# A change to a kernel

A Trainium2 kernel in raw Bass. Each change is traced through the code before it is run; then its result is given, and at the end why.

## The inputs

From the reference program:

~~~python
D_MODEL = 1024
BATCH = 1
SEQ = 256
DEPTH = 2
N_META = 16
N_MIXERS = 2
N_A_LAYERS = (DEPTH + 1) // 2
N_B_LAYERS = DEPTH // 2
DA_HEADS = 8
DA_HEAD_DIM = D_MODEL // (2 * DA_HEADS)
DA_V_DIM = 2 * DA_HEAD_DIM
Q_BLOCK = 128
SUBLN_EPS = 1e-5
RW_HEAD_DIM = 64
RW_HEADS = D_MODEL // RW_HEAD_DIM
RW_DECAY_LORA = 64
RW_AAA_LORA = 64
RW_GATE_LORA = 160
RW_N_MIX = 6
RW_LNX_EPS = 64e-5
D_FF = 2816
N_EXPERTS = 8
TOP_K = 2
D_FF_EXPERT = 3584
LN_EPS = 1e-5
DEEPNORM_ALPHA = (2.0 * DEPTH) ** 0.25
DEEPNORM_BETA = (8.0 * DEPTH) ** -0.25
N_EVEN = (DEPTH + 1) // 2
N_ODD = DEPTH // 2
MLA_HEADS = 8
MLA_Q_RANK = 384
MLA_KV_RANK = 256
MLA_NOPE = 64
MLA_ROPE = 32
MLA_V = 64
MLA_QK = MLA_NOPE + MLA_ROPE
RET_HEADS = 8
RET_DK = 64
RET_DV = 64
RET_CHUNK = 128
RET_DECAY_BASE = 5.0
GLA_HEADS = 4
GLA_DK = 128
GLA_DV = 256
GLA_GATE_RANK = 16
GLA_TAU = 16.0
GLA_CHUNK = 64
CONV_W = 3
ROPE_THETA = 10000.0
EPS = 1e-6
EVEN_OUT = MLA_HEADS * MLA_V + RET_HEADS * RET_DV
def setup_inputs(seed=0):
    out = dict(first_inputs(seed))
    for name, value in second_inputs(seed + 1).items():
        if name != "x":
            out[name + "_2"] = value
    return out
def setup_inputs(seed=0):
    import zlib
    import numpy as np
    out = dict(_drawn_inputs(seed))
    spreads = {}
    factors = {'attn_lam_k2': 5.596,
     'attn_subln_g': 2.674,
     'rw_k_k': 3.286,
     'rw_lnx_g': 3.473,
     'rw_lnx_b': 3.015,
     'mla_q_norm_2': 8.0,
     'mla_kv_norm_2': 8.0,
     'mla_q_head_norm_2': 8.0,
     'mla_k_head_norm_2': 8.0,
     'ret_out_norm_2': 18.808,
     'mix_norm_odd_2': 2.926,
     'gla_b_gate_fwd_2': 3.871,
     'gla_b_gate_bwd_2': 3.927,
     'gla_out_norm_2': 19.209,
     'ffn_conv_b_2': 13.97,
     'ffn_norm_2': 8.0}
    for name, (base, spread) in spreads.items():
        noise = np.random.default_rng([zlib.crc32(name.encode()), seed]).standard_normal(out[name].shape)
        drawn = base * np.exp(spread * noise) if base else spread * noise
        out[name] = __import__('jax').numpy.asarray(drawn.astype(out[name].dtype))
    for name, factor in factors.items():
        out[name] = (out[name] * factor).astype(out[name].dtype)
    return out
~~~

## The kernel

This version passes the check below. Parts that the changes do not touch are left out, as marked.

~~~python
import numpy as np
import concourse.bass as bass
from concourse import mybir
from contextlib import ExitStack, nullcontext
D, T0, T1, C = 1024, 272, 256, 56
FF, FE, NE = 2816, 3584, 8
ALPHA = float(4.0 ** 0.25)
LAM_INIT = 0.8 - 0.6 * float(np.exp(0.0))
BW = 3072
RING = 3
SLOTS = 2
PIECE = 1024
def tiles_of(name, get, nk, cols, wide=0):
    return [(name, get, nk, c0, cw, max(cw, wide)) for c0, cw in cols]
def cuts(n, w, c0=0):
# ... lines 16 to 89 left out
        for (name, get, nk, c0, cw, pw), x in b:
# ... lines 91 to 137 left out
    at, out = 0, {}
    for name, n, _ in items:
# ... lines 140 to 143 left out
    at, n = columns(items)
# ... lines 145 to 149 left out
def consts():
# ... lines 151 to 155 left out
    blk = ((p[:, None] // 64) == (p[None, :] // 64)).astype(f)
    i64, j64 = np.arange(64)[None, :], (p % 64)[:, None]
    c = [("ident", 128, lambda _: np.eye(128, dtype=f)),
         ("o1024", 128, full(1024)), ("o128", 128, full(128)), ("o256", 128, full(256)), ("o384", 128, full(384)),
         ("blk", 128, lambda _: blk), ("blk64", 128, lambda _: blk / f(64)),
         ("gm0", 64, lambda _: (j64 <= i64).astype(f)), ("gm1", 64, lambda _: (j64 > i64).astype(f))]
    for h in (16, 32):
        inv = (f(10000.0) ** (-np.arange(h, dtype=f) / f(h))).astype(f)
        c.append((f"inv{h}", h, lambda _, inv=inv: np.broadcast_to(inv[None], (128, len(inv)))))
    c.append(("centre", 128, lambda _: (np.eye(128) - blk / 64).astype(f)))
    head_of = (np.arange(30)[None, :] - 14 == p[:, None] // 64).astype(f)
    c.append(("heads64", 30, lambda _: head_of / f(64)))
    c.append(("s256", 7, lambda _: np.broadcast_to(((np.arange(7) == 3) / f(256)).astype(f)[None], (128, 7))))
    c.append(("before", 64, lambda _: np.broadcast_to((e8[None, :] < e8[:, None]).astype(f).reshape(1, 64), (128, 64))))
    c.append(("eps", 3, lambda _: np.broadcast_to(np.array([[1e-5, 1e-6, 64e-5]], f), (128, 3))))
    return c
def distances():
# ... lines 173 to 175 left out
        last = np.zeros((128, T0))
# ... lines 177 to 179 left out
    return [("negd", 4 * T0, lambda _: np.concatenate(far, axis=1).astype(f))]
def relatives():
    j2 = np.arange(256).reshape(2, 128).T
    rel = (np.arange(256)[None, None, :] - j2[:, :, None]).astype(np.float32)
    return [("relp", 512, lambda _: np.maximum(rel, 0).reshape(128, -1)),
            ("reln", 512, lambda _: np.maximum(-rel, 0).reshape(128, -1))]
def scan_consts():
    f = np.float32
# ... lines 188 to 194 stand in the diff
        c.append((f"lu{lv}", 64, lambda _, level=level: level(s, t).astype(f)))
        c.append((f"ld{lv}", 64, lambda _, level=level: level(t, s).astype(f)))
    at0 = np.ones(T0, f)
    at0[::C] = 0
    at1 = np.ones(T0, f)
    at1[[0, *range(T0 % C, T0, C)]] = 0
    for n, a in (("begin0", at0), ("begin1", at1)):
        c.append((n, T0, lambda _, a=a: np.broadcast_to(a[None], (128, T0))))
# ... lines 203 to 205 left out
def moe_consts():
    p = np.arange(128)
    f = np.float32
    return [("iota", 128, lambda _: np.broadcast_to(p.astype(f)[None], (128, 128))),
            ("lt", 128, lambda _: (p[:, None] < p[None, :]).astype(f)),
# ... lines 211 to 218 left out
        self.sem, self.n, self.at = sem, 0, {}
    def on(self, *key):
        self.n += 1
        if key:
            assert self.at.setdefault(key, self.n) == self.n, key
        return self.sem, 1
    def mark(self, *key):
        assert self.at.setdefault(key, self.n) == self.n, key
    def now(self):
        return self.sem, self.n
# ... lines 229 to 234 left out
    def wait_ge(self, *events):
        for sem, v in events:
            if v > self.past.get(id(sem), 0):
                self.eng.wait_ge(sem, v)
                self.past[id(sem)] = v
    def way(self):
        return Lane(self.eng, self.past)
class Counting:
# ... lines 243 to 245 left out
    tensor_copy = memset = tensor_reduce = reciprocal = copy_predicated = tensor_tensor_scan = step
# ... lines 247 to 255 left out
        self.at, self.gone = {}, {}
# ... lines 257 to 259 left out
    def take(self, key, n=1):
        b = self.turn
        if b % n or b + n > 8:
            b = -(-b // n) * n % 8
        self.turn = (b + n) % 8
        free = [ev for k in self.held[b:b + n] if k is not None for ev in self.gone.get(k, ())]
        self.held[b:b + n] = [key] * n
        self.at[key] = b
        return b, free
# ... lines 269 to 271 left out
def split_plan(blocks):
    flat = [(t, bi, x) for bi, (b, _) in enumerate(blocks) for t, x in b]
    high, low, slot, before = {}, {}, {}, {}
    at = {"next": 0, "piece": 0, "low": None, "ahead": True}
# ... lines 276 to 323 left out
def build(nc, x_d, ws_d, par_d, con_d, dis_d, scn_d, rel_d, ow_d, moe_d, pos_d, out_d):
# ... lines 325 to 328 left out
    with ctx:
# ... lines 330 to 339 left out
        AB = 8 * T0
        XW = AB + 112
        NL = 2 * SLOTS * BW + 4 * XW
# ... lines 343 to 348 left out
        scan_t = sb("scan_t", [128, NL])
# ... lines 350 to 360 left out
        ps_t = ctx.enter_context(nc.psum_tensor("ps", [128, 8, 512], fp32))
        PS = ps_t[:, :, :]
        def par(n):
            return par_t[:, pc[n][0]:pc[n][0] + pc[n][1]]
        def con(n):
            return con_t[:, cc[n][0]:cc[n][0] + cc[n][1]]
        def cut(t, off, *shape):
            n = int(np.prod(shape))
            assert off + n <= t.shape[1], (off, shape, t.shape)
            v = t[:, off:off + n]
            if len(shape) == 2:
                v = v.rearrange("p (a b) -> p a b", a=shape[0])
            if len(shape) == 3:
                v = v.rearrange("p (a b c) -> p a b c", a=shape[0], b=shape[1])
            return v
# ... lines 376 to 381 left out
        pe, dv, ac, po = (Signal(sem(f"s_{n}_done")) for n in ("pe", "dve", "act", "pool"))
        s_in = {n: sem(f"s_in_{n}") for n in ("x", "par", "con", "pos", "dis", "scn", "rel", "ow", "moe")}
# ... lines 384 to 390 left out
        psum = Banks()
# ... lines 392 to 395 left out
        flat, high_at, low_at, slot_of, slot_before = split_plan(blocks)
        tiles = {}
        for n, (t, _, _) in enumerate(flat):
# ... lines 399 to 498 left out
        def residual_pe(w, e, name, x, T, key, src, fill=None, each=0):
# ... lines 500 to 520 left out
        def layer_norm_dve(w, e, key, src, dst, small, T, x, then=None):
# ... lines 522 to 537 left out
        def layer_norm_act(w, e, key, src, dst, tmp, small, g, bb, x, *free, then=None):
# ... lines 539 to 542 left out
            e.activation(small, PS[:, psum[key, "var"], 0:small.shape[1]], ACT.Sqrt, bias=con("eps")[:, 0:1]).then_inc(*ac.on(key, "root"))
            psum.gone[key, "var"] = [ac.now()]
            for k in range(8):
                w.wait_ge(dv[key, "scaled", k])
                e.activation(dst[:, k, :], src[:, k, :], ACT.Identity, scale=par(g)[:, k:k + 1], bias=par(bb)[:, k:k + 1]).then_inc(*ac.on(key, "out", k))
# ... lines 548 to 590 left out
        X = cut(xt, 0, 8, T0)
# ... lines 592 to 620 left out
        def attention_pe(w, e):
# ... lines 622 to 674 left out
            for h in range(8):
                b, free = psum.take(("sub scale", h))
                w.wait_ge(*free, dv["sub scales"], IN_CON)
                e.matmul(PS[:, b, 0:T0], bc(con("ident")[0:8, h:h + 1], 128), a_small[0:8, :], start=True, stop=True).then_inc(*pe.on("sub scale", h))
# ... lines 679 to 681 left out
        def attention_dve(w, e):
            e.memset(PS, 0.0).then_inc(*dv.on("cleared"))
            for s in range(2):
                for v in (xh, xl):
                    e.memset(f32(v[s][:, AB:XW]), 0.0).then_inc(*dv.on())
# ... lines 687 to 722 left out
            def weigh(u):
                i = u % NB
                S, E, m = a_st[i], a_ex[i], a_sm[i]
# ... lines 726 to 731 left out
                e.scalar_tensor_tensor(out=S, in0=E[:, 1, :], scalar=m[:, 8:9], in1=E[:, 0, :], op0=MUL, op1=ADD).then_inc(*dv.on("weighed", u))
# ... lines 733 to 761 left out
        def attention_act(w, e):
# ... lines 763 to 773 left out
            for h in range(8):
                e.activation(slope[:, h, :], con("ident"), ACT.Copy, scale=-2.0 ** (-1 - h)).then_inc(*ac.on())
# ... lines 776 to 786 left out
            def turned(u):
                x, qi = UNITS[u]
                pt = PS[:, psum["turned", u], 0:384].rearrange("p (k q) -> p k q", k=3)
                dst = aP[x] if qi is None else aT[x % 2][:, :, 128 * qi:128 * qi + 128]
                w.wait_ge(pe["turned", u], *([pe["values", x - 2]] if qi is not None and x > 1 else []))
                e.activation(dst[:, 0:2, :], pt[:, 0:2, :], ACT.Copy).then_inc(*ac.on())
                e.activation(dst[0:16, 2, :], pt[0:16, 2, :], ACT.Copy).then_inc(*ac.on("turned", u))
                psum.gone["turned", u] = [ac.now()]
# ... lines 795 to 863 left out
        def ffn_dve(w, e):
# ... lines 865 to 867 left out
            e.tensor_tensor(own_share, own_share, par("mu10"), SUB).then_inc(*dv.on("own share"))
# ... lines 869 to 891 left out
        Rr, Kr, KK, Vr, Yb = (at(i * AB, 8, T0) for i in range(5))
# ... lines 893 to 896 left out
        CH = [(c0, min(C, T0 - c0)) for c0 in range(0, T0, C)]
# ... lines 898 to 958 left out
        def first_mix_dve(w, e, n):
            if 0 < n < 9:
                k = n - 1
                v, (m0, m1) = XS[:, k % 4, :], (par(f"mu{i}0")[:, k:k + 1] for i in range(2))
                w.wait_ge(ac["own share", k])
# ... lines 964 to 971 left out
        def first_mix_act(w, e, n):
            if n < 8:
                w.wait_ge(ac["ln01", "out", n], dv["own share"], *([dv["low", "mix0", n - 4]] if n > 3 else []))
                e.activation(XS[:, n % 4, :], X[:, n, :], ACT.Identity, scale=own_share[:, n:n + 1]).then_inc(*ac.on("own share", n))
# ... lines 976 to 1012 left out
        def project_act(w, e):
            first_mix_act(w, e, 8)
            w.wait_ge(*bar("ffn"))
            for m, dst in enumerate((Rr, Kr, Vr)):
# ... lines 1017 to 1050 left out
        sc, ns = columns(scan_consts())
        scn = cut(scan_t, 8 * 8 * T0, ns)
        def sn(name):
            return scn[:, sc[name][0]:sc[name][0] + sc[name][1]]
        ka_rest, ka_rest2 = (cut(scan_t, 8 * 8 * T0 + ns + 8 * i, 8) for i in range(2))
        ring_flat = ring[:, :, :].rearrange("p a b -> p (a b)")
# ... lines 1057 to 1073 stand in the diff
                self.x_level, self.y_level = ("lu", "ld") if n == 0 else ("ld", "lu")
                self.x_side, self.y_side = (1, 0) if n == 0 else (0, 1)
# ... lines 1076 to 1086 stand in the diff
            return slice(64 * (i % 4), 64 * (i % 4) + n)
        def side(v, lv, s):
            m = 2 ** lv
            if len(v.shape) == 2:
                return v.rearrange("q (b s m) -> q b s m", s=2, m=m)[:, :, s, :]
            return v.rearrange("q i (b s m) -> q i b s m", s=2, m=m)[:, :, :, s, :]
        def halves(v, lv):
            return v.rearrange("q (i b m) -> q i b m", i=8, m=2 ** lv)
        def spread(v, lv):
            return v.rearrange("q x (i t) -> q (x i) t", i=4)[:, :, 0:32].rearrange("q i (b m) -> q i b m", m=2 ** lv)
        def level_mask(name, lv, s, n=8):
            m = side(sn(f"{name}{lv}").bitcast(u32), lv, s)
            return m[:, None, :, :].broadcast_to([128, n, 32 // 2 ** lv, 2 ** lv])
        def eights(b, n=64):
            return PS[:, b:b + 2, 0:256].rearrange("q x (i t) -> q x i t", i=4)[:, :, :, 0:n]
        def pairs(v):
            return v.rearrange("q (x i) t -> q x i t", x=2)
        def fours(v, lv):
            return v.rearrange("q x (i b m) -> q x i b m", i=4, m=2 ** lv)
# ... lines 1106 to 1108 left out
        ow = cut(Kr.rearrange("p a t -> p (a t)"), 0, nw)
# ... lines 1110 to 1112 left out
        def streams(steps, bonus, late):
# ... lines 1114 to 1116 left out
                next(runs[0])
            for _ in range(PREPARE + 2):
                for g in runs:
                    next(g)
            runs.append(bonus())
            while runs:
# ... lines 1123 to 1128 stand in the diff
                d = dirs[n]
                for hf in range(2):
                    for name, src in (("w2", HW), ("a2", HA)):
                        for i in range(4):
                            b, free = psum.take((name, n, hf, i))
                            w.wait_ge(*free)
                            c = 128 * (4 * hf + i)
                            e.matmul(PS[:, b, 0:T0], sn(name)[64 * n:64 * n + 64, c:c + 128], src[64 * n:64 * n + 64, :], start=True, stop=True).then_inc(
# ... lines 1137 to 1142 left out
                for ci, c in enumerate(d.order):
                    u = (n, ci)
                    c0, cn = CH[c]
                    cs = slice(c0, c0 + cn)
                    for q in range(2):
                        b, free = psum.take(("G", *u, q), 2)
# ... lines 1149 to 1185 stand in the diff
                        if lv < 5:
# ... lines 1187 to 1211 stand in the diff
                    yield
# ... lines 1213 to 1219 stand in the diff
                        b, free = psum.take(("S", *u), 2)
                        w.wait_ge(*free)
# ... lines 1222 to 1251 stand in the diff
                for k in range(8):
                    for n in range(2):
                        b, free = psum.take(("out a", n, k))
                        w.wait_ge(*free)
                        e.matmul(PS[:, b, 0:T0], sn("a2")[64 * n:64 * n + 64, 128 * k:128 * k + 128], HA[64 * n:64 * n + 64, :], start=True, stop=True).then_inc(
                            *pe.on("out a", n, k))
# ... lines 1258 to 1275 left out
        def scan_act(w, e):
            w.wait_ge(IN_SCN, IN_PAR)
            def steps(n):
                d = dirs[n]
                for hf in range(2):
                    d0 = slice(4 * hf, 4 * hf + 4)
                    t1, t2, cum = d.t1[hf], d.t2[hf], d.AR[:, 0, d0, :]
                    for name, dst, bias in (("w2", t1, f"w0{n}"), ("a2", t2, f"a0{n}")):
# ... lines 1284 to 1288 left out
                        if name == "a2":
                            w.wait_ge(ac.now(), dv["k_a rest"])
                            for i in range(4):
                                k = 4 * hf + i
                                e.activation(d.BK[:, 1, k, :], t2[:, i, :], ACT.Identity, scale=par("k_a")[:, k:k + 1], bias=ka_rest[:, k:k + 1]).then_inc(*ac.on())
# ... lines 1294 to 1296 left out
                    e.activation(d.AR[:, 1, d0, :], cum, ACT.Exp, scale=lam_w).then_inc(*ac.on("decay", n, hf))
# ... lines 1298 to 1302 left out
                def identity(ci):
                    if ci < NC:
                        w.wait_ge(*([pe["N", n, ci - 1]] if ci else [dv["prepared", n, 1]]))
                        for v in (d.X, d.Y):
                            e.activation(v, sn("id2")[:, None, :].broadcast_to([128, 8, 64]), ACT.Copy).then_inc(*ac.on())
                        ac.mark("identity", n, ci)
                identity(0)
                for ci, c in enumerate(d.order):
# ... lines 1311 to 1323 stand in the diff
                        w.wait_ge(pe["T", *u, lv])
                        b = psum["T", *u, lv]
                        e.activation(side(d.T.rearrange("q (x i) t -> q x (i t)", x=2), lv, d.y_side), PS[:, b:b + 2, 0:128].rearrange("q x (i m) -> q x i m", m=2 ** lv), ACT.Copy).then_inc(*ac.on("T", *u, lv))
                        psum.gone["T", *u, lv] = [ac.now()]
                        yield
                        yield
                    w.wait_ge(pe["Z", *u])
                    e.activation(pairs(d.Z), eights(psum["Z", *u]), ACT.Copy).then_inc(*ac.on("Z", *u))
# ... lines 1332 to 1338 stand in the diff
                        identity(ci + 1)
                        yield
                    if y_first(n, c):
                        w.wait_ge(pe["y", *u])
                        e.activation(pairs(Yb[:, :, c0:c0 + cn]), eights(psum["y", *u], cn), ACT.Copy).then_inc(*ac.on("y", c))
                        psum.gone["y", *u] = [ac.now()]
                    yield
            def bonus():
                for k in range(8):
# ... lines 1348 to 1354 left out
                    e.activation(VV[:, k, :], VV[:, k, :], ACT.Identity, scale=par("k_a")[:, k:k + 1], bias=ka_rest2[:, k:k + 1]).then_inc(*ac.on("key of out", k))
# ... lines 1356 to 1367 left out
        def scan_dve(w, e):
# ... lines 1369 to 1372 left out
            def steps(n):
                d = dirs[n]
                for hf in range(2):
                    d0 = slice(4 * hf, 4 * hf + 4)
                    kk, r = KK[:, d0, :], Rr[:, d0, :]
                    t1, t2 = d.t1[hf], d.t2[hf]
                    A, R, B, K = d.AR[:, 0, d0, :], d.AR[:, 1, d0, :], d.BK[:, 0, d0, :], d.BK[:, 1, d0, :]
                    for i in range(4):
# ... lines 1381 to 1384 left out
                        e.tensor_tensor_scan(cum, sn(f"begin{n}"), ld, 0.0, MUL, ADD).then_inc(*dv.on())
# ... lines 1386 to 1395 left out
                    m = (NC - 1) * C
                    if n == 0:
                        e.tensor_copy(d.PC[:, d0, 0:NC - 1], R[:, :, 0:m].rearrange("q i (c t) -> q i c t", t=C)[:, :, :, C - 1]).then_inc(*dv.on())
                        e.tensor_copy(d.PC[:, d0, NC - 1:NC], R[:, :, T0 - 1:T0]).then_inc(*dv.on())
                    else:
                        e.tensor_copy(d.PC[:, d0, 0:NC - 1], R[:, :, 0:m].rearrange("q i (c t) -> q i c t", t=C)[:, :, :, 0]).then_inc(*dv.on())
# ... lines 1402 to 1408 left out
                    e.scalar_tensor_tensor(out=A, in0=kk, scalar=-1.0, in1=t1, op0=MUL, op1=MUL).then_inc(*dv.on("prepared", n, hf))
                    yield
                for ci, c in enumerate(d.order):
                    u = (n, ci)
                    c0, cn = CH[c]
# ... lines 1414 to 1420 stand in the diff
                    w.wait_ge(ac["identity", *u], dv.now(), pe["Ut", *u])
                    b = psum["Ut", *u]
                    m = sn(f"{d.y_level}0")[:, 0:cn].bitcast(u32)
# ... lines 1424 to 1432 stand in the diff
                        yield
                        if lv < 5:
                            b = psum["Y", *u, lv]
                            w.wait_ge(pe["Y", *u, lv])
                            e.copy_predicated(side(d.Y, lv, d.y_side), level_mask(d.y_level, lv, d.y_side), spread(PS[:, b:b + 2, :], lv)).then_inc(*dv.on("Y", *u, lv))
# ... lines 1438 to 1448 stand in the diff
                    yield
                    if ci < NC - 1:
                        b = psum["S", *u]
                        decay = d.PC[:, :, c:c + 1].broadcast_to([128, 8, 64])
                        w.wait_ge(pe["S", *u])
                        if ci:
                            e.tensor_tensor(pairs(d.S), pairs(d.S), eights(b), ADD).then_inc(*dv.on())
                            psum.gone["S", *u] = [dv.now()]
                            w.wait_ge(dv.now())
                            e.tensor_tensor(d.S, d.S, decay, MUL).then_inc(*dv.on("S", *u))
                        else:
                            e.tensor_tensor(pairs(d.S), eights(b), pairs(decay), MUL).then_inc(*dv.on("S", *u))
                            psum.gone["S", *u] = [dv.now()]
                        yield
                    if not y_first(n, c):
                        b = psum["y", *u]
                        w.wait_ge(pe["y", *u], ac["y", c])
                        y = Yb[:, :, c0:c0 + cn]
                        e.tensor_tensor(pairs(y), pairs(y), eights(b, cn), ADD).then_inc(*dv.on())
                        psum.gone["y", *u] = [dv.now()]
                    yield
            def quad(k):
                if k >= 0:
                    w.wait_ge(pe["quad", k])
                    e.tensor_tensor(VV[:, k, :], PS[:, psum["quad", k], 0:T0], Vr[:, k, :], MUL).then_inc(*dv.on("bonus", k))
# ... lines 1474 to 1504 left out
        YG, SQ = (cut(scan_t, 2 * SLOTS * BW + i * XW, 8, T0) for i in (1, 3))
        x_ro = Parts("rwkv out", 0, 8, T0, 1)
        def out_pe(w, e):
            w.wait_ge(*bar("scan"))
            for k in range(8):
                b, free = psum.take(("centred", k))
                w.wait_ge(*free, IN_CON)
                e.matmul(PS[:, b, 0:T0], con("centre"), Yb[:, k, :], start=True, stop=True).then_inc(*pe.on("centred", k))
            b, free = psum.take(("y var",))
            w.wait_ge(*free)
            for k in range(8):
                w.wait_ge(ac["y square", k])
                last = e.matmul(PS[0:16, b, 0:T0], con("heads64")[:, 14 - 2 * k:30 - 2 * k], SQ[:, k, :], start=k == 0, stop=k == 7)
# ... lines 1518 to 1526 left out
        def out_act(w, e):
# ... lines 1528 to 1533 left out
            e.activation(rs[0:16, :], PS[0:16, psum["y var",], 0:T0], ACT.Sqrt, bias=con("eps")[0:16, 2:3]).then_inc(*ac.on("y root"))
# ... lines 1535 to 1570 left out
        def out_pool(w, e):
            w.wait_ge(*bar("scan"))
            w.wait_ge(IN_CON)
            e.tensor_copy(heads_out[0:16], bc(con("ident")[0:16, 0:16, None], 16, 64)).then_inc(*po.on("heads out"))
            po.mark("out")
        T = T1
# ... lines 1577 to 1584 left out
        def take(*shape):
            nonlocal moe_o
            v = cut(moe_ar, moe_o, *shape)
            moe_o += int(np.prod(shape))
            return v
        m_con = take(nm)
        iota, before, ones = (m_con[:, mc[n][0]:mc[n][0] + 128] for n in ("iota", "lt", "ones"))
# ... lines 1592 to 1594 left out
        s1, m_pos, m_place, row = take(8), take(24), take(2, 8), take(16)
# ... lines 1596 to 1631 left out
        def router_pe(w, e):
# ... lines 1633 to 1648 left out
            for j in range(2):
# ... lines 1650 to 1653 left out
                last.then_inc(*pe.on("by token", j))
# ... lines 1655 to 1664 left out
            w.wait_ge(*free, dv["chosen"], dv["by token", 1])
# ... lines 1666 to 1678 left out
        def router_dve(w, e):
            def by_token_low(j):
                b = psum["by token", j]
                w.wait_ge(ac["by token", j])
                e.tensor_tensor(by_token(xl, j).rearrange("p (n c) -> p n c", n=2), PS[:, b:b + 2, :],
                                f32(by_token(xh, j)).rearrange("p (n c) -> p n c", n=2), SUB).then_inc(*dv.on("by token", j))
# ... lines 1685 to 1699 left out
            for j in range(2):
# ... lines 1701 to 1705 left out
                e.tensor_tensor(g2[:, j], g2[:, j], con("before").rearrange("p (e j) -> p e j", e=8), MUL).then_inc(*dv.on())
# ... lines 1707 to 1742 left out
        def router_act(w, e):
            w.wait_ge(dv["logits less max"])
            e.activation(lg, lg, ACT.Exp).then_inc(*ac.on("router exp"))
            for j in range(2):
                src = PS[:, psum["by token", j]:psum["by token", j] + 2, :]
                w.wait_ge(pe["by token", j], pe["after", "rw_o"])
                e.activation(by_token(xh, j).rearrange("p (n c) -> p n c", n=2), src, ACT.Copy).then_inc(*ac.on("by token", j))
            for i, (a, z) in enumerate(SLICES):
                w.wait_ge(loaded_moe(0, i), pe["block", flat[tiles["rw_o"][-1]][1]])
                e.activation(sh[0][:, a:z], raw(0)[:, a:z], ACT.Copy).then_inc(*ac.on("moe high", i))
            for j in range(2):
                src = PS[:, psum["by token", j]:psum["by token", j] + 2, :]
                w.wait_ge(dv["by token", j])
# ... lines 1756 to 1764 left out
        pf, vf, af, of = few_of
# ... lines 1766 to 1823 left out
        def few_act(w, e):
# ... lines 1825 to 1840 left out
            def kept(x):
                w.wait_ge(pf["down", NF * (x + 1) - 1], af["choice turned", x], *([pf["scattered", x - 1, 1]] if x else []))
                e.activation(OE[0].rearrange("p (n c) -> p n c", n=2), PS[:, 4:6, :], ACT.Identity, scale=gate_of[x % 2]).then_inc(*af.on("kept", x))
# ... lines 1844 to 2053 left out
        def moe_end_act(w, e):
# ... lines 2055 to 2057 left out
            e.activation(row[:, 10:11], con("o1024")[:, 0:1], ACT.Sqrt).then_inc(*ac.on())
# ... lines 2059 to 2062 left out
            e.activation(row[:, 6:8], row[:, 4:6], ACT.Sqrt, scale=1.0 / 1024, bias=con("eps")[:, 0:1]).then_inc(*ac.on("row root"))
            split_high(w, e, "after moe", pieces=(2,))
            for p in range(4):
                if p % 2 == 0:
                    w.wait_ge(pe["summed", p])
                    for d in (2 * p, 2 * p + 1):
                        src, g, b = summed(d)
                        e.activation(X2[:, d, :], src, ACT.Identity, bias=b, scale=g).then_inc(*ac.on("n_even", "input", d))
# ... lines 2071 to 2079 left out
        class Scaled:
# ... lines 2081 to 2086 left out
            def high_act(self, w, e, k, *free):
                w.wait_ge(self.input(k), IN_PAR, *free)
                e.activation(self.x.h[:, k, :], self.src[:, k, :], ACT.Identity, scale=self.gain(k)).then_inc(*ac.on("high", self.x.name, k))
# ... lines 2090 to 2098 left out
            def scale_act(self, w, e):
                w.wait_ge(pe[self.key, "var"], IN_CON)
                e.activation(self.scale, PS[:, psum[self.key, "var"], 0:T], ACT.Sqrt, bias=con("eps")[:, 1:2]).then_inc(*ac.on(self.key, "root"))
# ... lines 2102 to 2105 left out
            def by_token_pe(self, w, e):
# ... lines 2107 to 2110 left out
                last.then_inc(*pe.on(self.key, "by token"))
            def by_token_dve(self, w, e, out):
                w.wait_ge(pe[self.key, "by token"])
                e.tensor_copy(out, PS[:, psum[self.key, "by token"], 0:2]).then_inc(*dv.on(self.key, "by token"))
# ... lines 2115 to 2177 left out
        def even_pe(w, e):
# ... lines 2179 to 2246 left out
            def rscore(g):
                b, free = psum.take(("ret score", g), 2)
                w.wait_ge(*free, ac["ret turned", 1, 1])
                for j in range(2):
                    for c in range(2):
                        rows = slice(64 * c, 64 * c + 64)
# ... lines 2253 to 2276 left out
            for k in range(4):
                b, free = psum.take(("ret scale", k))
                w.wait_ge(*free, dv["ret scales"], po["head rows"])
# ... lines 2280 to 2282 left out
        def even_act(w, e):
# ... lines 2284 to 2296 left out
            for n, i in enumerate(tiles["e_t"]):
# ... lines 2298 to 2307 left out
                w.wait_ge(pe["e_t", n, 1], dv["n_even", "by token"])
                e.activation(KQV[:, 1, a:a + cw], PS[:, psum["e_t", n, 1], 0:cw], ACT.Identity, scale=e_token[:, 1:2]).then_inc(*ac.on("e_t", n))
# ... lines 2310 to 2317 left out
            e.activation(lr_scale, PS[:, psum["low rank",], 0:4], ACT.Sqrt, bias=con("eps")[:, 1:2]).then_inc(*ac.on("low rank root"))
            psum.gone["low rank",] = [ac.now()]
            def head_root(a):
                m = heads[a][2]
                w.wait_ge(dv["head sums", a])
                e.activation(ss[:, 1, m:m + 2], ss[:, 0, m:m + 2], ACT.Sqrt, scale=1.0 / 96, bias=con("eps")[:, 1:2]).then_inc(*ac.on("head roots", a))
# ... lines 2324 to 2335 left out
            for n, i in enumerate(tiles["ukv"]):
                split_high(w, e, i)
                for j in range(2):
                    v, r = PS[:, psum["ukv", n, j], 0:512].rearrange("p (h c) -> p h c", h=4), lr_scale[:, 2 + j:3 + j]
                    w.wait_ge(pe["ukv", n, j])
                    e.activation(KM[:, j, 4 * n:4 * n + 4, 0:64], v[:, :, 0:64], ACT.Identity, scale=r).then_inc(*ac.on())
                    e.activation(VM[:, j, 4 * n:4 * n + 4, :], v[:, :, 64:128], ACT.Identity, scale=r).then_inc(*ac.on())
# ... lines 2343 to 2402 left out
            e.activation(e_small[0:8, :], PS[0:8, psum["ret squares",], 0:T], ACT.Sqrt, bias=con("eps")[0:8, 1:2]).then_inc(*ac.on("ret root"))
# ... lines 2404 to 2411 left out
        def even_dve(w, e):
            w.wait_ge(dv.now(), IN_POS, IN_CON)
            e.tensor_copy(posf[:, 0:2], pos_t[:, 0:2]).then_inc(*dv.on())
            def angle(i):
# ... lines 2416 to 2418 left out
                for j in range(2):
                    e.tensor_scalar(a[:, j, :], con(f"inv{hlf}"), posf[:, j:j + 1], None, MUL).then_inc(*dv.on())
# ... lines 2421 to 2538 left out
            def distances(g):
                D = Dt[g % 3]
# ... lines 2541 to 2578 left out
        def even_pool(w, e):
# ... lines 2580 to 2586 left out
            e.tensor_copy(head_rows[0:8], bc(con("ident")[0:8, 0:8, None], 8, 64)).then_inc(*po.on("head rows"))
# ... lines 2588 to 2699 left out
        one = at(o + 48, T)
# ... lines 2701 to 2715 left out
        def odd_pe(w, e):
# ... lines 2717 to 2738 left out
            for n in range(2):
# ... lines 2740 to 2742 left out
                for c in range(4):
                    rows = slice(64 * (c % 2), 64 * (c % 2) + 64)
# ... lines 2745 to 2759 left out
            def state(i):
                w.wait_ge(*([dv["gla state", i - 1]] if i > 1 else [ac["gla state"]] if i else [*free, ac["keys turned", 1, 1]]))
                for h in range(4):
                    for n in range(2):
                        c = (i, 3 - i)[n]
                        rows = slice(64 * (c % 2), 64 * (c % 2) + 64)
# ... lines 2766 to 2779 left out
            for j in range(2):
                for h in range(4):
                    for v in range(2):
                        for c in (2 * j, 2 * j + 1):
                            rows = slice(64 * (c % 2), 64 * (c % 2) + 64)
# ... lines 2785 to 3150 left out
~~~

## The check

Each version is built for the chip and then run in the instruction-level simulator with its race detector on. The run must end, and the outputs must be finite and agree with the reference within bounds. A version can fail by a data race, a semaphore race, a deadlock, NaN or inf, wrong values, a read of memory that it has not written, or a refusal by the build. The simulator fills memory that was never written with NaN and refuses most reads of bytes that still belong to an earlier tile.

## Change 1, to the kernel above

~~~diff
--- before.py
+++ after.py
@@ -188,7 +188,8 @@
     s, t = (np.arange(128) % 64)[:, None], np.arange(64)[None, :]
     c = [("gm0", 2 * C, lambda _: np.concatenate([s < t[:, 0:C], s <= t[:, 0:C]], axis=1).astype(f)),
          ("gm1", 2 * C, lambda _: np.concatenate([s > t[:, 0:C], s >= t[:, 0:C]], axis=1).astype(f)),
-         ("id2", 64, lambda _: (s == t).astype(f))]
+         ("id2", 64, lambda _: (s == t).astype(f)),
+         ("rows", 8, lambda _: np.concatenate([s < n for n in (C, T0 % C) * 4], axis=1).astype(f))]
     for lv in range(6):
         def level(a, b, lv=lv):
             return ((a >> (lv + 1)) == (b >> (lv + 1))) & (((a >> lv) & 1) == 0) & (((b >> lv) & 1) == 1)
@@ -1057,17 +1058,19 @@
         class Direction:
             def __init__(self, n, t, o):
                 self.BK, self.AR = cut(scan_t, n * 4 * AB, 2, 8, T0), cut(scan_t, n * 4 * AB + 2 * AB, 2, 8, T0)
+                self.flat = cut(scan_t, n * 4 * AB, 4 * AB)
                 self.t1, self.t2 = ([cut(t, o + (2 * hf + i) * 4 * T0, 4, T0) for hf in range(2)] for i in range(2))
                 def tile(*shape):
                     nonlocal o
                     v = cut(t, o, *shape)
                     o += int(np.prod(shape))
                     return v
-                self.G = tile(8, 2, 2 * C)
-                self.X, self.Y, self.T, self.N = (tile(8, 64) for _ in range(4))
+                self.G = tile(16, 2 * C)
+                self.X, self.Y, self.T = (tile(8, 64) for _ in range(3))
                 self.Z = self.T
                 self.BKt = tile(8, 2, 64)
-                self.Vt, self.S = tile(8, 64), tile(8, 64)
+                self.NV = tile(16, 64)
+                self.S = tile(8, 64)
                 self.PC = cut(scan_t, 8 * 8 * T0 + ns + 16, 8, NC) if n == 0 else tile(8, NC)
                 self.order = range(NC) if n == 0 else range(NC - 1, -1, -1)
                 self.mask = sn(f"gm{n}")
@@ -1076,11 +1079,17 @@
         dirs = [Direction(0, ring_flat, BW + 256), Direction(1, arena, tail_o)]
         HEADS = [(i + 4 * x, p) for i in range(4) for x in range(2) for p in range(2)]
         STRAIGHT = [(i, p) for i in range(8) for p in range(2)]
-        STRAIGHT_LAST = STRAIGHT[8:] + STRAIGHT[:8]
+        SAME = [(i, p) for i, p in HEADS if i // 4 != p]
+        OTHER = [(i, p) for i, p in HEADS if i // 4 == p]
+        TILES = [i + 4 * x for i in range(4) for x in range(2)]
         def own(p, n=64):
             return slice(64 * p, 64 * p + n)
-        def turned(i, p, n=64):
-            return own(p if i < 4 else 1 - p, n)
+        def part(j, i, n=64):
+            return own(j ^ (i // 4), n)
+        def g_slot(i, p):
+            return 8 * (i // 2 % 2) + 4 * p + 2 * (i // 4) + i % 2
+        def y_slot(i, p):
+            return 4 * p + i % 4
         def bank(b, i):
             return b + i // 4
         def col(i, n=64):
@@ -1123,6 +1132,9 @@
                 runs = [g for g in runs if next(g, "end") != "end"]
         def y_first(n, c):
             return c < 3 if n == 0 else c > 2
+        def window(d, j, i, c0):
+            a = j * AB + i * T0 + c0
+            return d.flat[:, a:a + 64]
         def scan_pe(w, e):
             w.wait_ge(ac["project"], IN_SCN)
             def steps(n):
@@ -1149,37 +1161,39 @@
                         w.wait_ge(*free)
                         for i, p in HEADS:
                             if i // 2 % 2 == q:
+                                x = 128 * (g_slot(i, p) % 4)
                                 for j in range(2):
-                                    x = 256 * (i % 2) + 128 * j
-                                    out = PS[turned(i, p, cn), bank(b, i), x:x + 2 * C].rearrange("s (r t) -> s r t", r=2)[:, :, 0:cn]
-                                    last = e.matmul(out, d.BK[own(p), j, i, cs], d.AR[own(p), :, i, cs], start=True, stop=True)
+                                    out = PS[part(j, i), b + p, x:x + 2 * C].rearrange("s (r t) -> s r t", r=2)[:, :, 0:cn]
+                                    last = e.matmul(out, window(d, j, i, c0)[own(p)], d.AR[own(p), :, i, cs], start=True, stop=True)
                         last.then_inc(*pe.on("G", *u, q))
                         if q == 0:
-                            b, free = psum.take(("Vt", *u), 2)
+                            b, free = psum.take(("Vt", *u))
                             w.wait_ge(*free)
-                            for i, p in HEADS:
-                                last = e.matmul(PS[turned(i, p, cn), bank(b, i), col(i)], Vr[own(p), i, cs], con("ident")[own(p), own(p)], start=True, stop=True)
+                            rows = min(64, T0 - c0)
+                            for i in TILES:
+                                x = 128 * (i % 4)
+                                last = e.matmul(PS[part(1, i, rows), b, x:x + 128], Vr[:, i, c0:c0 + rows], con("ident"), start=True, stop=True)
                             last.then_inc(*pe.on("Vt", *u))
                         yield
                     b, free = psum.take(("Ut", *u), 2)
                     w.wait_ge(*free)
                     for i, p in HEADS:
-                        last = e.matmul(PS[turned(i, p, cn), bank(b, i), col(i, cn)], d.AR[own(p), 0, i, cs], d.BK[own(p), 0, i, cs], start=True, stop=True)
+                        last = e.matmul(PS[part(0, i, cn), b + p, col(i, cn)], d.AR[own(p), 0, i, cs], d.BK[own(p), 0, i, cs], start=True, stop=True)
                     last.then_inc(*pe.on("Ut", *u))
                     b, free = psum.take(("BKt", *u), 2)
                     w.wait_ge(*free)
                     for j in range(2):
-                        for i, p in HEADS:
-                            x = 128 * (i % 4) + 64 * j
-                            last = e.matmul(PS[turned(i, p, cn), bank(b, i), x:x + 64], d.BK[own(p), j, i, cs], con("ident")[own(p), own(p)], start=True, stop=True)
+                        for i in TILES:
+                            x = 128 * (i % 4)
+                            last = e.matmul(PS[part(j, i), bank(b, i), x:x + 128], window(d, j, i, c0), con("ident"), start=True, stop=True)
                     last.then_inc(*pe.on("BKt", *u))
                     yield
                     for lv in range(1, 6):
                         b, free = psum.take(("T", *u, lv), 2)
                         w.wait_ge(*free, dv["Y", *u, lv - 1])
                         for i, p in HEADS:
-                            last = e.matmul(fours(PS[own(p, cn), b:b + 2, 0:128], lv)[:, i // 4, i % 4], d.G[turned(i, p, cn), i, 0, 0:cn],
-                                            side(d.Y[turned(i, p, cn), i, :], lv, d.y_side), start=True, stop=True)
+                            last = e.matmul(fours(PS[own(p, cn), b:b + 2, 0:128], lv)[:, i // 4, i % 4], d.G[part(0, i, cn), g_slot(i, p), 0:cn],
+                                            side(d.Y[part(0, i, cn), y_slot(i, p), :], lv, d.y_side), start=True, stop=True)
                         last.then_inc(*pe.on("T", *u, lv))
                         yield
                         w.wait_ge(ac["T", *u, lv], dv["X", *u, lv - 1])
@@ -1187,25 +1201,25 @@
                             b, free = psum.take(("Y", *u, lv), 2)
                             w.wait_ge(*free)
                             for i, p in HEADS:
-                                last = e.matmul(spread(PS[turned(i, p), b:b + 2, :], lv)[:, i], d.X[own(p, cn), i, :],
+                                last = e.matmul(spread(PS[part(0, i), b:b + 2, :], lv)[:, y_slot(i, p)], d.X[own(p, cn), i, :],
                                                 side(d.T[own(p, cn), i, :], lv, d.y_side), start=True, stop=True)
                             last.then_inc(*pe.on("Y", *u, lv))
                         b, free = psum.take(("X", *u, lv), 2)
                         w.wait_ge(*free)
                         for i, p in HEADS:
-                            last = e.matmul(spread(PS[turned(i, p), b:b + 2, :], lv)[:, i], d.T[own(p, cn), i, :], side(d.X[own(p, cn), i, :], lv, d.x_side), start=True, stop=True)
+                            last = e.matmul(spread(PS[own(p), b:b + 2, :], lv)[:, i], d.T[own(p, cn), i, :], side(d.X[own(p, cn), i, :], lv, d.x_side), start=True, stop=True)
                         last.then_inc(*pe.on("X", *u, lv))
                         yield
                     b, free = psum.take(("Z", *u), 2)
                     w.wait_ge(*free, ac["Vt", *u])
                     for i, p in HEADS:
-                        last = e.matmul(PS[own(p, cn), bank(b, i), col(i)], d.G[turned(i, p, cn), i, 1, 0:cn], d.Vt[turned(i, p, cn), i, :], start=i % 4 == 0, stop=not ci and i % 4 == 3)
+                        last = e.matmul(PS[own(p, cn), bank(b, i), col(i)], d.G[part(1, i, cn), g_slot(i, p), 0:cn], d.NV[part(1, i, cn), 2 * i + p, :], start=i % 4 == 0, stop=not ci and i % 4 == 3)
                     if ci:
                         last.then_inc(*pe.on())
                         across = pe.now()
                         w.wait_ge(dv["S", n, ci - 1])
-                        for i, p in STRAIGHT:
-                            if (i, p) == (4, 0):
+                        for i, p in SAME + OTHER:
+                            if (i, p) == OTHER[0]:
                                 w.wait_ge(across)
                             last = e.matmul(PS[own(p, cn), bank(b, i), col(i)], d.AR[own(p), 0, i, cs], d.S[own(p), i, :], start=False, stop=i % 4 == 3)
                     last.then_inc(*pe.on("Z", *u))
@@ -1213,7 +1227,7 @@
                     b, free = psum.take(("N", *u), 2)
                     w.wait_ge(*free, ac["Z", *u], dv["X", *u, 5])
                     for i, p in HEADS:
-                        last = e.matmul(PS[turned(i, p, cn), bank(b, i), col(i)], d.X[own(p, cn), i, 0:cn], d.Z[own(p, cn), i, :], start=True, stop=True)
+                        last = e.matmul(PS[part(0, i), b + p, col(i)], d.X[own(p, cn), i, :], d.Z[own(p, cn), i, :], start=True, stop=True)
                     last.then_inc(*pe.on("N", *u))
                     yield
                     if ci < NC - 1:
@@ -1222,30 +1236,21 @@
                     by, free = psum.take(("y", *u), 2)
                     w.wait_ge(*free)
                     if ci:
-                        for i, p in STRAIGHT_LAST:
+                        for i, p in STRAIGHT:
                             last = e.matmul(PS[own(p), bank(by, i), col(i, cn)], d.S[own(p), i, :], d.AR[own(p), 1, i, cs], start=i % 4 == 0, stop=False)
-                            if (i, p) == (7, 1):
-                                last.then_inc(*pe.on())
-                                straight = pe.now()
-                        w.wait_ge(straight)
-                    for i, p in HEADS:
-                        t = turned(i, p, cn)
-                        e.matmul(PS[own(p), bank(by, i), col(i, cn)], d.Vt[t, i, :], d.G[t, i, 1, C:C + cn], start=not ci and i % 4 == 0, stop=False)
+                        last.then_inc(*pe.on())
+                        straight = pe.now()
+                    w.wait_ge(ac["N", *u])
                     if ci < NC - 1:
                         w.wait_ge(ac["BKt", *u])
-                        for i, p in HEADS:
-                            t = turned(i, p, cn)
-                            e.matmul(PS[own(p), bank(b, i), col(i)], d.BKt[t, i, 1, :], d.Vt[t, i, :], start=i % 4 == 0, stop=False)
-                        w.wait_ge(ac["N", *u])
-                        for i, p in HEADS:
-                            t = turned(i, p, cn)
-                            last = e.matmul(PS[own(p), bank(b, i), col(i)], d.BKt[t, i, 0, :], d.N[t, i, :], start=False, stop=i % 4 == 3)
+                        for i, p in STRAIGHT:
+                            last = e.matmul(PS[own(p), bank(b, i), col(i)], d.BKt[:, i, p, :], d.NV[:, 2 * i + p, :], start=i % 4 == 0, stop=i % 4 == 3)
                         last.then_inc(*pe.on("S", *u))
                         yield
-                    w.wait_ge(ac["N", *u])
-                    for i, p in HEADS:
-                        t = turned(i, p, cn)
-                        last = e.matmul(PS[own(p), bank(by, i), col(i, cn)], d.N[t, i, :], d.G[t, i, 0, C:C + cn], start=False, stop=i % 4 == 3)
+                    if ci:
+                        w.wait_ge(straight)
+                    for i, p in STRAIGHT:
+                        last = e.matmul(PS[own(p), bank(by, i), col(i, cn)], d.NV[:, 2 * i + p, :], d.G[:, g_slot(i, p), C:C + cn], start=not ci and i % 4 == 0, stop=i % 4 == 3)
                     last.then_inc(*pe.on("y", *u))
                     yield
             def bonus():
@@ -1311,13 +1316,16 @@
                     u = (n, ci)
                     c0, cn = CH[c]
                     w.wait_ge(pe["Vt", *u])
-                    e.activation(pairs(d.Vt), eights(psum["Vt", *u]), ACT.Copy).then_inc(*ac.on("Vt", *u))
+                    real = sn("rows")[:, int(cn < C):int(cn < C) + 1]
+                    for x in range(2):
+                        e.activation(d.NV[own(1 - x), 8 * x:8 * x + 8, :].rearrange("q i t -> q (i t)"), PS[own(1 - x), psum["Vt", *u], :], ACT.Identity, scale=real[own(1 - x)]).then_inc(*ac.on())
+                    ac.mark("Vt", *u)
                     psum.gone["Vt", *u] = [ac.now()]
                     yield
                     yield
                     w.wait_ge(pe["BKt", *u])
                     b = psum["BKt", *u]
-                    e.activation(d.BKt.rearrange("q (x i) j t -> q x (i j t)", x=2), PS[:, b:b + 2, :], ACT.Copy).then_inc(*ac.on("BKt", *u))
+                    e.activation(d.BKt.rearrange("q (x i) p t -> q x (i p t)", x=2), PS[:, b:b + 2, :], ACT.Copy).then_inc(*ac.on("BKt", *u))
                     psum.gone["BKt", *u] = [ac.now()]
                     yield
                     for lv in range(1, 6):
@@ -1332,7 +1340,10 @@
                     psum.gone["Z", *u] = [ac.now()]
                     yield
                     w.wait_ge(pe["N", *u])
-                    e.activation(pairs(d.N), eights(psum["N", *u]), ACT.Copy).then_inc(*ac.on("N", *u))
+                    b = psum["N", *u]
+                    for x in range(2):
+                        e.activation(d.NV[own(x), 8 * x:8 * x + 8, :].rearrange("q (i p) t -> q p i t", p=2), PS[own(x), b:b + 2, 0:256].rearrange("q p (i t) -> q p i t", i=4), ACT.Identity, scale=real[own(x)]).then_inc(*ac.on())
+                    ac.mark("N", *u)
                     psum.gone["N", *u] = [ac.now()]
                     yield
                     if ci < NC - 1:
@@ -1414,7 +1425,7 @@
                     for q in range(2):
                         b = psum["G", *u, q]
                         w.wait_ge(pe["G", *u, q])
-                        e.tensor_tensor(d.G.rearrange("s (x q i) j t -> s x q (i j) t", x=2, q=2)[:, :, q], PS[:, b:b + 2, :].rearrange("s x (i t) -> s x i t", i=4)[:, :, :, 0:2 * C],
+                        e.tensor_tensor(d.G[:, 8 * q:8 * q + 8, :].rearrange("s (p k) t -> s p k t", p=2), PS[:, b:b + 2, :].rearrange("s x (i t) -> s x i t", i=4)[:, :, :, 0:2 * C],
                                         d.mask[:, None, None, :].broadcast_to([128, 2, 4, 2 * C]), MUL).then_inc(*dv.on())
                         psum.gone["G", *u, q] = [dv.now()]
                         yield
@@ -1424,9 +1435,13 @@
                     e.copy_predicated(pairs(d.Y[:, :, 0:cn]), m[:, None, None, :].broadcast_to([128, 2, 4, cn]), eights(b, cn)).then_inc(*dv.on("Y", *u, 0))
                     psum.gone["Ut", *u] = [dv.now()]
                     m = side(sn(f"{d.x_level}0")[:, 0:C].bitcast(u32), 0, d.x_side)[:, None, :, :].broadcast_to([128, 4, C // 2, 1])
-                    e.copy_predicated(side(d.X[:, 0:4, 0:C], 0, d.x_side), m, side(d.G[:, 0:4, 0, 0:C], 0, d.x_side)).then_inc(*dv.on())
-                    for p in range(2):
-                        e.copy_predicated(side(d.X[own(p), 4:8, 0:C], 0, d.x_side), m[own(1 - p)], side(d.G[own(1 - p), 4:8, 0, 0:C], 0, d.x_side)).then_inc(*dv.on())
+                    for x in range(2):
+                        for p in range(2):
+                            h = own(x)
+                            for q in range(2):
+                                k = 4 * x + 2 * q
+                                g = d.G[h, g_slot(k, p):g_slot(k, p) + 2, 0:C]
+                                e.copy_predicated(side(d.X[own(p), k:k + 2, 0:C], 0, d.x_side), m[h, 0:2], side(g, 0, d.x_side)).then_inc(*dv.on())
                     dv.mark("X", *u, 0)
                     yield
                     for lv in range(1, 6):
@@ -1438,11 +1453,7 @@
                             psum.gone["Y", *u, lv] = [dv.now()]
                         w.wait_ge(pe["X", *u, lv])
                         b = psum["X", *u, lv]
-                        m = level_mask(d.x_level, lv, d.x_side, 4)
-                        e.copy_predicated(side(d.X[:, 0:4, :], lv, d.x_side), m, spread(PS[:, b:b + 2, :], lv)[:, 0:4]).then_inc(*dv.on())
-                        for p in range(2):
-                            e.copy_predicated(side(d.X[own(p), 4:8, :], lv, d.x_side), m[own(1 - p)], spread(PS[own(1 - p), b:b + 2, :], lv)[:, 4:8]).then_inc(*dv.on())
-                        dv.mark("X", *u, lv)
+                        e.copy_predicated(side(d.X, lv, d.x_side), level_mask(d.x_level, lv, d.x_side), spread(PS[:, b:b + 2, :], lv)).then_inc(*dv.on("X", *u, lv))
                         psum.gone["X", *u, lv] = [dv.now()]
                         yield
                     yield
~~~

### Trace

**Step 1. The diff, hunk by hunk.**
- `scan_consts`: adds `("rows", 8, ...)`, so `ns` grows by 8 columns.
- `Direction`: adds `flat`; `G` becomes `tile(16, 2 * C)`; `N` and `Vt` become `NV = tile(16, 64)`.
- Helpers: `turned` and `STRAIGHT_LAST` go; `SAME`, `OTHER`, `TILES`, `part`, `g_slot`, `y_slot`, `window` come.
- `scan_pe`: G, Vt, Ut, BKt, T, Y, X, Z, N, S and y get new partitions, banks and slots. Vt takes one bank. S and y contract over 128 rows.
- `scan_act`: Vt and N are copied into `NV` by two activations each, scaled by `real`.
- `scan_dve`: G evacuation, X level 0 and the X levels follow the new layout.

**Step 2. Space and the constant.** `s` is [128,1], and the list `(C, T0 % C) * 4` is 56, 48 repeated, so eight columns concatenate. `int(cn < C)` picks column 0 (rows below 56) or 1 (rows below 48). The tile totals agree: 16·112 = 8·2·112 for G, and N 512 + Vt 512 = NV 1024. In `scan_t`, NL = 12288 + 9152 = 21440 and the prepared data takes 17408. The printed constants add 112+112+64+8+768+544 = 1608. Lines 203 to 205 are left out, so the exact remainder cannot be formed. Growth is 32 bytes per partition.

**Step 3. Does `window` leave written memory?** Chunks start at 0, 56, 112, 168, 224, the last with cn 48. At c0=0 the window reads columns 0..63, eight past the chunk. At c0=224 it reads 224..287, sixteen past the row, into tile i+1. For j=1, i=7 it ends at AB+1904+288 = 2·AB+16, inside `flat`, on `AR[:,0,0,0:16]`. That is the A operand, written by the instruction carrying `prepared`. The G wait sits in the omitted lines 1137 to 1142, but G q=0 already needs i = 0, 1, 4, 5 and all of AR for them, hence both halves. BK and AR are not rewritten in the printed chunk loop. The extra values are neighbouring scan data and finite.

**Step 4. Does garbage reach results?** G rows 56..63 under `gm0` (s<t, t≤55) are zero. Under `gm1` (s>t) they are kept. T and Z read only `part(..., cn)` rows. S and y read all 128 rows, but `NV` rows at or above cn are multiplied by `real` = 0. With finite garbage on both sides the product is zero. Vt itself writes `rows = min(64, T0 - c0)`: 64 at c0=0 and c0=168, 48 at c0=224. Activation then reads PSUM rows 48..63 that this Vt did not write. `e.memset(PS, 0.0)` in `attention_dve` cleared all of PSUM once, and later contents are matmul results, so those bytes are written and finite; scale 0 removes them.

**Step 5. Layout of G.** For i=5, p=1: q=0, slot 0+4+2+1 = 7, x = 384, bank b+1, half `j ^ 1`. DVE writes `d.G[:, 8q:8q+8]` as (p k) with p = bank and k = x/128, so slot 4+3 = 7. Agreed. For i=2, p=0: q=1, slot 8, k=0. Agreed. Each half receives all 64 rows.

**Step 6. Row tiles against PSUM banks.** The Trainium skill's PSUM page says two TensorE writes from different row tiles of one tiling mode into one bank × quadrant raise a collision.
- G, Ut, Y, N: row tile p, bank b+p; separate banks.
- T: row tile i//4, bank b+i//4.
- X: row tile p, half `own(p)`; one bank, different quadrants.
- Z: i<4 uses row tile 1 in bank b; i≥4 uses row tile 0 in bank b+1. SAME, (0,1),(4,0),(1,1)…, repeats those row tiles in those banks. OTHER changes row tile, and its first entry meets `w.wait_ge(across)`, which covers all Z matmuls; SAME occupies the other half.
- y: K=64 writes, then `w.wait_ge(straight)` before the K=128 writes when ci>0.
- S: K=128 throughout. Vt and BKt: K=128 only.

No pair is left unordered.

**Step 7. Accumulation flags.** A start clears bits over the bank × quadrants written. Z: (0,0),(0,1),(4,0),(4,1) start each bank half first. S: `start=i % 4 == 0` occurs once per bank half, at its first matmul. y at ci=0 starts in the NV loop; at ci>0 in the state loop, followed by `start=False`. Sums survive.

**Step 8. NV and BKt contents.** Vt for x=0 writes `own(1)`, slots 0..7, from columns 128·i+64·p; the slot is 2i+p and the half is `part(1,i)`. N for x=0 writes `own(0)`, slots 0..7 viewed as p i t, from bank b+p; the half is `part(0,i)`. For x=1 both halves swap. BKt places j=0 in `part(0,i)` and j=1 in `part(1,i)`, split by p through the 128-wide identity. So S = B·N + K·V and y likewise, row for row.

**Step 9. X and Y.** Level 0, x=1, p=0, q=1: k=6, `g_slot(6,0)` = 8+0+2 = 10, two slots for i=6,7, read in `own(1)`, where j=0 of i≥4 lies, and written to `X[own(0), 6:8]`. The mask is cut with the same `h`, so the two SBUF inputs start in one quadrant. G was waited through `dv.now()`. Later X levels come out in `own(p)` at index i, so one copy suffices. Y goes to half i//4, slot 4p+i%4, bank b+p; `pairs` and `spread` read it so. T reads `G[part(0,i,cn)]` and `Y[part(0,i,cn)]` on equal partitions.

**Step 10. Is N with all 64 X columns safe?** X columns 56..63 in rows below cn start as zeros of `id2`, and level products there multiply finite T columns written at that level. N rows at or above cn are then scaled by 0.

**Step 11. Waits and slot reuse.** S and y need V and N, and S also needs BKt. `ac["N"]` follows the Vt copies on Activation's own count, and `ac["BKt"]` is still waited before S. The next chunk's write to `NV` waits `pe["Vt"]`, issued after the previous y; matmuls complete in program order. `ac.mark` names the second increment, after both copies. Yields per chunk are unchanged. PE met the N wait in this same step before, so no cycle is added. `take(("Vt", *u))` uses one even bank, and a following two-bank take rounds up. The skipped bank keeps its old holder, whose release a later taker waits for. How single-bank bonus takes fall into the gap depends partly on omitted lines.

**Step 12. Operands.** Activation takes PSUM and a [64,1] scale on matching partitions, with at most three free dimensions. Outputs fit one bank: 4·128 = 512 fp32.

**Step 13. Weighing.** No fault was found. The riskiest access is the over-wide window feeding full-row S and y matmuls; `scale=real[...]` on both NV copies closes it. The remaining doubt is the omitted constants and the bank order around the bonus stream. The forecast is that the version passes.

Verdict before the run: it passes the check (chance of passing: 85 in 100).

### Result

The version passed the check.

## Why change 1 passed

A near version failed with a data race:

~~~text
PsumBankConflict: PSUM bank conflict (core 0): PE WRITE(ps) and the earlier PE WRITE(ps) both use PSUM bank 6, partitions 0-31, and nothing orders them: the earlier instruction is PE instruction #3338 and engine PE is only synchronized with PE instructions through #3317. PSUM collision: two Tensor Engine matmuls from different row tiles (stationary operands at SBUF partitions 0 and 64, tiling mode 64x64) write the same PSUM bank quadrant (partitions 0-63 and 0-63) without ordering. The PE array runs different row tiles of one tiling mode concurrently; on trn2 this is NRT error 1004 (PSUM_COLLISION) at 4 or more fp32 columns per matmul and silently wrong sums at 1-2 columns.
[cut]
~~~

From that version to this one (the hunks that bear on the fault; 5 others are left out):

~~~diff
--- before.py
+++ after.py
@@ -1087,4 +1087,6 @@
         def part(j, i, n=64):
             return own(j ^ (i // 4), n)
+        def g_slot(i, p):
+            return 8 * (i // 2 % 2) + 4 * p + 2 * (i // 4) + i % 2
         def y_slot(i, p):
             return 4 * p + i % 4
@@ -1160,7 +1162,7 @@
                         for i, p in HEADS:
                             if i // 2 % 2 == q:
-                                x = 256 * (i % 2) + 128 * p
+                                x = 128 * (g_slot(i, p) % 4)
                                 for j in range(2):
-                                    out = PS[part(j, i), bank(b, i), x:x + 2 * C].rearrange("s (r t) -> s r t", r=2)[:, :, 0:cn]
+                                    out = PS[part(j, i), b + p, x:x + 2 * C].rearrange("s (r t) -> s r t", r=2)[:, :, 0:cn]
                                     last = e.matmul(out, window(d, j, i, c0)[own(p)], d.AR[own(p), :, i, cs], start=True, stop=True)
                         last.then_inc(*pe.on("G", *u, q))
@@ -1424,5 +1426,5 @@
                         b = psum["G", *u, q]
                         w.wait_ge(pe["G", *u, q])
-                        e.tensor_tensor(d.G.rearrange("s (x q i) p t -> s x q (i p) t", x=2, q=2)[:, :, q], PS[:, b:b + 2, :].rearrange("s x (i t) -> s x i t", i=4)[:, :, :, 0:2 * C],
+                        e.tensor_tensor(d.G[:, 8 * q:8 * q + 8, :].rearrange("s (p k) t -> s p k t", p=2), PS[:, b:b + 2, :].rearrange("s x (i t) -> s x i t", i=4)[:, :, :, 0:2 * C],
                                         d.mask[:, None, None, :].broadcast_to([128, 2, 4, 2 * C]), MUL).then_inc(*dv.on())
                         psum.gone["G", *u, q] = [dv.now()]
~~~

Rule, from the skill page on PSUM and from the message: matmuls of different row tiles of one tiling mode must not write one bank × quadrant unordered; one queue is not enough.

The riskiest place is the G products. Their stationary operand `window(d, j, i, c0)[own(p)]` makes p the row tile, while `part(j, i)` no longer depends on p, so both heads of a tile land on the same partitions. What separates them is the bank: `out = PS[part(j, i), b + p, ...]`. Each bank of the pair receives one row tile only. `g_slot` with `x = 128 * (g_slot(i, p) % 4)` gives the four products in each half of a bank separate columns, and the `tensor_tensor` evacuation reads the same order.

The near version wrote `bank(b, i)`, which is b + i//4. Heads (i, 0) and (i, 1) then shared bank and half in different columns, and nothing waits between them. The message fits: stationary operands at partitions 0 and 64, mode 64x64, partitions 0-63 twice, bank 6. It does not name the pair; it is likely G with j = 0, i < 4, b = 6.

The kernel before the change also used `bank(b, i)`, but `turned(i, p, cn)` put the two row tiles in opposite halves. On a chip: not run.

The trace in hindsight. The forecast was right. Step 6 decided it: it compares row tile with bank for every product and gives G as "row tile p, bank b+p", the very point on which the near version failed. Step 5 recounts correctly: slot 7, column 384, bank b+1 for i=5, p=1.



Steps 2, 3 and 11 rested in part on left-out lines: the constants after `begin1`, the place of the G wait, and the bonus stream's bank takes. In the simulator the pass settles those doubts about space, the over-wide window and bank order; it settles nothing about the chip.

To carry over. When a change moves TensorE outputs so that their partitions no longer follow the row tile of the stationary operand, list row tile, tiling mode, bank and half for each product, and check that two row tiles of one tiling mode never meet in one bank × quadrant without a wait or an explicit drain.
